# A change to a kernel

A Trainium2 kernel in raw Bass. Each change is traced through the code before it is run; then its result is given, and at the end why.

## The inputs

From the reference program:

~~~python
D_MODEL = 1024
BATCH = 1
SEQ = 512
DEPTH = 2
GRID_W = 64
CTX_LEN = 256
HEAD_DIM = 64
A_HEADS = D_MODEL // 128
A_KV_HEADS = A_HEADS // 4
A_GROUP = A_HEADS // A_KV_HEADS
B_HEADS = D_MODEL // 256
B_VDIM = 2 * HEAD_DIM
A_WIDTH = A_HEADS * HEAD_DIM
B_WIDTH = B_HEADS * B_VDIM
D_MIX = A_WIDTH + B_WIDTH
A_Q = A_HEADS * HEAD_DIM
A_KV = A_KV_HEADS * HEAD_DIM
B_QK = B_HEADS * 2 * HEAD_DIM
B_V = B_HEADS * B_VDIM
COL_SIZES = (A_Q, A_KV, A_KV, B_QK, B_QK, B_V)
D_IN = sum(COL_SIZES)
D_FF = ((8 * D_MODEL // 3 + 127) // 128) * 128
CONV_W = 3
Q_BLOCK = 128
ROPE_THETA = 10000.0
EPS = 1e-6
kernel_name = "hybrid_gqa_diffattn_convffn_dit"
_drawn_inputs = setup_inputs
def setup_inputs(seed: int = 0) -> dict:
    key = jax.random.key(seed)
    ks = jax.random.split(key, 24)
    f32 = jnp.float32
    nrm = lambda k, shape, s: jax.random.normal(k, shape, f32) * s
    return {
        "x": nrm(ks[0], (BATCH, SEQ, D_MODEL), 1.0),
        "c": nrm(ks[1], (BATCH, D_MODEL), 1.0),
        "ctx": nrm(ks[2], (BATCH, CTX_LEN, D_MODEL), 1.0),
        "c_ctx": nrm(ks[3], (D_MODEL,), 1.0),
        "w_ada": nrm(ks[4], (DEPTH, D_MODEL, 6 * D_MODEL), 0.3 * D_MODEL ** -0.5),
        "b_ada": nrm(ks[5], (DEPTH, 6 * D_MODEL), 0.02),
        "g_attn": 1.0 + nrm(ks[6], (DEPTH, D_MODEL), 0.02),
        "w_in": nrm(ks[7], (DEPTH, D_MODEL, D_IN), D_MODEL ** -0.5),
        "g_qa": 1.0 + nrm(ks[8], (DEPTH, HEAD_DIM), 0.02),
        "g_ka": 1.0 + nrm(ks[9], (DEPTH, HEAD_DIM), 0.02),
        "lam_q1": nrm(ks[10], (DEPTH, HEAD_DIM), 0.1),
        "lam_k1": nrm(ks[11], (DEPTH, HEAD_DIM), 0.1),
        "lam_q2": nrm(ks[12], (DEPTH, HEAD_DIM), 0.1),
        "lam_k2": nrm(ks[13], (DEPTH, HEAD_DIM), 0.1),
        "g_sub": 1.0 + nrm(ks[14], (DEPTH, B_VDIM), 0.02),
        "w_o": nrm(ks[15], (DEPTH, D_MIX, D_MODEL), D_MIX ** -0.5),
        "g_ffn": 1.0 + nrm(ks[16], (DEPTH, D_MODEL), 0.02),
        "w_up": nrm(ks[17], (DEPTH, D_MODEL, 2 * D_FF), D_MODEL ** -0.5),
        "conv_w": nrm(ks[18], (DEPTH, CONV_W, 2 * D_FF), CONV_W ** -0.5),
        "conv_b": nrm(ks[19], (DEPTH, 2 * D_FF), 0.02),
        "w_down": nrm(ks[20], (DEPTH, D_FF, D_MODEL), D_FF ** -0.5),
        "g_final": 1.0 + nrm(ks[21], (D_MODEL,), 0.02),
    }
def setup_inputs(seed=0):
    import zlib
    import numpy as np
    out = dict(_drawn_inputs(seed))
    spreads = {}
    factors = {'g_attn': 8.0,
     'g_qa': 8.0,
     'g_ka': 8.0,
     'lam_q1': 8.0,
     'lam_k1': 8.0,
     'lam_q2': 4.483,
     'lam_k2': 3.747,
     'g_sub': 8.0,
     'g_ffn': 8.0,
     'conv_b': 8.0,
     'g_final': 2.742}
    for name, (base, spread) in spreads.items():
        noise = np.random.default_rng([zlib.crc32(name.encode()), seed]).standard_normal(out[name].shape)
        drawn = base * np.exp(spread * noise) if base else spread * noise
        out[name] = __import__('jax').numpy.asarray(drawn.astype(out[name].dtype))
    for name, factor in factors.items():
        out[name] = (out[name] * factor).astype(out[name].dtype)
    return out
~~~

## The kernel

This version passes the check below. Parts that the changes do not touch are left out, as marked.

~~~python
import math
from contextlib import ExitStack
import concourse.bass as bass
from concourse import mybir
D = 1024
DEPTH = 2
SEQ, CTX = 512, 256
TOK = SEQ + CTX
GRID_W = 64
P = 128
HD = 64
KT = D // P
A_HEADS, A_KV, B_HEADS = D // 128, D // 512, D // 256
FF_TILES = ((8 * D // 3 + 127) // 128)
EPS = 1e-6
SCALE = HD ** -0.5
N_ADA = 6 * KT
UNIT = 1024
PARTS = [8, 8, FF_TILES - 16]
IN_TILES = 3 * A_HEADS // 4 + 3 * B_HEADS
FIRST_TILES = 2
B_TILE = 6
HEAD_ROWS = 2 * (B_TILE - 1)
LAYER_UNITS = IN_TILES + KT + 2 * FF_TILES + len(PARTS) * KT
N_UNITS = DEPTH * LAYER_UNITS
RAW, RING = 2, 4
PROBS = 8
TURNS = 2
K_STEP = {0: 2, 1: 4}
FIRST_ADA = 2 * KT
FIRST_GROUP = 4
# ... lines 32 to 37 stand in the diff
S_GATTN = S_BADA + DEPTH * N_ADA
S_GFFN = S_GATTN + DEPTH * KT
S_GFIN = S_GFFN + DEPTH * KT
S_CONV = S_GFIN + KT
S_GSUB = S_CONV + DEPTH * 2 * FF_TILES * 4
S_GQ = S_GSUB + DEPTH
S_GK = S_GQ + DEPTH
S_SEL = S_GK + DEPTH
S_C = S_SEL + 5 * HEAD_ROWS
S_END = S_C + 2 * KT
LAM_COLS = DEPTH * 4 * HD
def token_groups(l):
    return [(0, SEQ), (SEQ, TOK)] if l < DEPTH - 1 else [(0, SEQ)]
def unit0(l):
    return l * LAYER_UNITS
def in_unit(l, u):
    return unit0(l) + u
def wo_unit(l):
    return unit0(l) + IN_TILES
def up_unit(l, part):
    return wo_unit(l) + KT + sum(2 * n + KT for n in PARTS[:part])
def down_unit(l, part):
    return up_unit(l, part) + 2 * PARTS[part]
def bank_of(c):
    return 2 * ((c % LAYER_UNITS - IN_TILES) % 4)
def unit_runs(a, b):
    runs = []
    while a < b:
        n = (b - a) // RING
        runs.append((a, RING, n) if n else (a, b - a, 1))
        a += runs[-1][1] * runs[-1][2]
    return runs
def evac_index(n):
    l, r = divmod(n, LAYER_UNITS)
    return l * (LAYER_UNITS - IN_TILES) + r - IN_TILES
def unit_kind(u):
    if u < B_TILE:
        return "kv"[u] if u < FIRST_TILES else "q"
    return "kvq"[(u - B_TILE) % 3]
def unit_groups(l, u):
    return token_groups(l) if unit_kind(u) == "q" else [(0, SEQ), (SEQ, TOK)]
def unit_banks(u):
    return {0: (0, 1), 1: (2, 3), 2: (4, 5), 3: (6, 7), 4: (0, 1), 5: (2, 3), 6: (0, 1)}.get(u, (7, 7))
def mixing_plan(l, counts):
    ops = []
# ... lines 83 to 89 left out
    for g, j, half in a_order:
        t0 = groups[g][0] + half * 256
        items.append(dict(kind="A", g=g, j=j, t0=t0, t1=t0 + 256, lanes=4))
# ... lines 93 to 116 left out
    for y in units:
# ... lines 118 to 120 left out
        else:
            w = windows[(u - B_TILE) // 3]
            at = spread(*w, 4)[(u - B_TILE) % 3:][:1] * 3
            step = (w[1] - w[0]) / 3
            at = [w[0] + step * ((u - B_TILE) % 3 + f) for f in (0, .5, 1)]
# ... lines 126 to 162 left out
    def rope(y):
        u = y["u"]
        before = rope_free.get(u < 12)
        y["temps"] = None
        if u >= 12 and not before:
            y["temps"] = [it for it in items if it["kind"] == "A"][-1]["S"][-1]
# ... lines 169 to 257 left out
    def home(y):
# ... lines 259 to 261 left out
        elif b == 1:
            last = [it for it in items if it["kind"] == "A" and it["j"] == 2][-1]
# ... lines 264 to 268 left out
    def attention(it):
# ... lines 270 to 339 left out
        for j, kt in enumerate(it["kt"]):
# ... lines 341 to 355 left out
            if j == 0:
                need += [prev_item["done"]] if prev_item else plan["FM"]
# ... lines 358 to 368 left out
        it["done"] = it["OC"]
        if not B:
            it["OA"] = op("DVE", "OA", .68, n + .9, [it["OC"]], it=it)
            it["done"] = it["OA"]
# ... lines 373 to 426 left out
def backbone(nc, x_in, cc_in, small_in, lam_in, tab_in, sel_in, first_in, ada_in, w_in, out, x_spill):
# ... lines 428 to 434 left out
    KB = 1024
    R_X = base
    R_H = R_X + 32 * KB
    R_QKV = R_H + 48 * KB
    R_O = R_QKV + 54 * KB
# ... lines 440 to 443 left out
    def place(name, shape, dt, offset):
        return nc.alloc_sbuf_tensor_at(name, shape, dt, offset=offset)
# ... lines 446 to 452 left out
    x_sb = place("x_sb", [P, KT, TOK], f32, R_X)
    p_sb = place("p_sb", [P, PROBS, TOK], f32, R_X)
    pt_hi = [place(f"pt_hi{i}", [P, SEQ], f32r, R_X + (24 + 4 * i) * KB) for i in range(TURNS)]
    pt_lo = [place(f"pt_lo{i}", [P, SEQ], f32r, R_X + (26 + 4 * i) * KB) for i in range(TURNS)]
    ka_hi = place("ka_hi", [P, TOK], f32r, R_QKV)
    ka_lo = place("ka_lo", [P, TOK], f32r, R_QKV + 3 * KB)
    va = place("va", [P, TOK // P, 2, 2, HD], f32r, R_QKV + 6 * KB)
    qa_hi = [place(f"qa_hi{j}", [P, TOK], f32r, R_QKV + (12 + 6 * j) * KB) for j in range(4)]
    qa_lo = [place(f"qa_lo{j}", [P, TOK], f32r, R_QKV + (15 + 6 * j) * KB) for j in range(4)]
    a_raw = [place(f"a_raw{u}", [P, TOK], f32, R_QKV + (36 + 3 * u) * KB) for u in range(B_TILE)]
    a_sq = [place(f"a_sq{i}", [P, TOK], f32, R_X + (12 + 3 * i) * KB) for i in range(2)]
    sel_rows = place("sel_rows", [HEAD_ROWS, 5, P], f32, R_X + 18 * KB)
    head_r = place("head_r", [HEAD_ROWS, TOK], f32, R_X + 20 * KB + 512)
    b_home = [36, 12, 36, 12]
    kb_hi = [place(f"kb_hi{b}", [P, TOK], f32r, R_QKV + (b_home[b] + 0) * KB) for b in range(B_HEADS)]
    kb_lo = [place(f"kb_lo{b}", [P, TOK], f32r, R_QKV + (b_home[b] + 3) * KB) for b in range(B_HEADS)]
    qb_hi = [place(f"qb_hi{b}", [P, TOK], f32r, R_QKV + (b_home[b] + 6) * KB) for b in range(B_HEADS)]
    qb_lo = [place(f"qb_lo{b}", [P, TOK], f32r, R_QKV + (b_home[b] + 9) * KB) for b in range(B_HEADS)]
    vb_hi = [place(f"vb_hi{b}", [P, TOK // P, P], f32r, R_QKV + (b_home[b] + 12) * KB) for b in range(B_HEADS)]
    vb_lo = [place(f"vb_lo{b}", [P, TOK // P, P], f32r, R_QKV + (b_home[b] + 15) * KB) for b in range(B_HEADS)]
    ptmp = [place(f"ptmp{i}", [P, TOK], f32, R_QKV + (30 + 3 * i) * KB) for i in range(2)]
    b_raw = [place(f"b_raw{i}", [P, TOK], f32, R_O + (18 + 3 * i) * KB) for i in range(2)]
    rope_at = [R_O + 12 * KB, R_QKV]
    straight = [place(f"straight{i}", [P, SEQ], f32, rope_at[i]) for i in range(2)]
    swapped = [place(f"swapped{i}", [P, SEQ], f32, rope_at[i] + 2 * KB) for i in range(2)]
    c_bc = place("c_bc", [P, 2, D], f32, R_X + 24 * KB)
    sqsum = place("sqsum", [P, TOK], f32, R_QKV + 48 * KB)
    h_hi = place("h_hi", [P, KT, TOK], f32r, R_H)
    h_lo = place("h_lo", [P, KT, TOK], f32r, R_H + 24 * KB)
    y_sb = place("y_sb", [P, KT, SEQ], f32, R_H)
    osq = place("osq", [P, 2, TOK], f32, R_QKV + 48 * KB)
    oh = place("oh", [P, KT, TOK], f32r, R_QKV)
    ol = place("ol", [P, KT, TOK], f32r, R_QKV + 24 * KB)
    a_hi = place("a_hi", [P, 8, TOK], f32r, R_QKV)
    a_lo = place("a_lo", [P, 8, TOK], f32r, R_QKV + 24 * KB)
    o_sb = place("o_sb", [P, KT, TOK], f32, R_O)
    conv_g = place("conv_g", [P, TOK], f32, R_O)
    conv_v = place("conv_v", [P, TOK], f32, R_O + 3 * KB)
    sqt = place("sqt", [P, 2, TOK], f32, R_O)
    ht = place("ht", [P, 2, TOK], f32, R_O + 6 * KB)
    ada_first = place("ada_first", [P, FIRST_ADA, D], f32, R_H)
    mod_row = place("mod_row", [2, FIRST_ADA * P], f32, R_QKV + 20 * KB)
    ada_b = [place(f"ada_b{i}", [P, D], f32, R_O + (14 + 4 * i) * KB) for i in range(2)]
    ada_junk = place("ada_junk", [P, D], bf16, R_O + 12 * KB)
    ada_lead = [place(f"ada_lead{i}", [P, D], f32, R_QKV + (28 + 4 * i) * KB) for i in range(2)]
    junk_lead = place("junk_lead", [P, D], bf16, R_O + 16 * KB)
    ada_mid = place("ada_mid", [P, MID_SLOTS, D], f32, R_H)
    lamv = place("lamv", [P, DEPTH, 4, HD], f32, R_O)
    w_raw = place("w_raw", [P, RAW, UNIT], f32, R_W)
    w_hi = place("w_hi", [P, RING, UNIT], f32r, R_W + 8 * KB)
    w_lo = place("w_lo", [P, RING, UNIT], f32r, R_W + 24 * KB)
    tabs = place("tabs", [P, 2, SEQ], f32, R_TAB)
    sm = small("sm", [P, S_END])
    mod = small("mod", [P, 2, DEPTH * N_ADA])
    ada_sum = small("ada_sum", [P, 2, 4])
    gs1 = small("gs1", [P, 2, KT])
    gs2 = small("gs2", [P, 2, KT])
    silu_cols = small("silu_cols", [P, KT, 2])
    eps = small("eps", [P, 1])
    zero = small("zero", [P, 1])
    act_scrap = small("act_scrap", [P, 1])
    lamw = small("lamw", [P, 4])
    nlam = small("nlam", [P, DEPTH])
    gsub = small("gsub", [P, DEPTH])
    gq_scaled = small("gq_scaled", [P, DEPTH])
    nb = small("nb", [P, 8])
    rs = small("rs", [P, 8])
    ri = small("ri", [P, 8])
    rl = small("rl", [P, 8])
    n_sd = small("n_sd", [P, 24])
    n_r = small("n_r", [P, 24])
    assert at[0] <= nc.sbuf_usable_end, (at[0], nc.sbuf_usable_end)
    def ada_place(c, i=0):
        if isinstance(i, int) and c < 3 * KT:
            return ada_lead[c % 2], c_bc, junk_lead
        return ada_b[c % 2], c_bc, ada_junk
    def raw_of(y):
        return a_raw[y["u"]] if y["u"] < B_TILE else b_raw[y["u"] % 2]
    def halves_of(y):
        u = y["u"]
        if u == 0:
            return ka_hi, ka_lo
        if u < B_TILE:
            return qa_hi[u - FIRST_TILES], qa_lo[u - FIRST_TILES]
        b = (u - B_TILE) // 3
        return (kb_hi[b], kb_lo[b]) if y["what"] == "k" else (qb_hi[b], qb_lo[b])
    ident = sm[:, S_IDENT:S_IDENT + P]
    ones = sm[:, S_ONES:S_ONES + P]
    ctx = ExitStack()
    with ctx:
        ps = ctx.enter_context(nc.psum_tensor("ps", [P, 8, 512], f32))
        def sem(name):
            return ctx.enter_context(nc.semaphore(name))
        small_loaded = sem("small_loaded")
        x_loaded = sem("x_loaded")
        c_loaded = sem("c_loaded")
        c_ready = sem("c_ready")
        silu_cols_done = sem("silu_cols_done")
        mod_row_done = sem("mod_row_done")
        mod_row_copied = sem("mod_row_copied")
        first_mod_done = sem("first_mod_done")
        ada_loaded = [sem("ada_loaded0"), sem("ada_loaded1")]
        first_ada_loaded = [sem(f"first_ada_loaded{i}") for i in range(FIRST_ADA // FIRST_GROUP)]
        ada_used = sem("ada_used")
        w_loaded = [sem("w_loaded0"), sem("w_loaded1")]
        w_hi_done = sem("w_hi_done")
        w_lo_done = sem("w_lo_done")
        unit_done = sem("unit_done")
        proj_done = sem("proj_done")
        proj_copied = sem("proj_copied")
        squared = sem("squared")
        swapped_done = sem("swapped_done")
        straight_done = sem("straight_done")
        swapped_scaled = sem("swapped_scaled")
        roped_done = sem("roped_done")
        head_ss_done = sem("head_ss_done")
        head_sd_done = sem("head_sd_done")
        head_r_done = sem("head_r_done")
        head_spread = sem("head_spread")
        head_normed = sem("head_normed")
        qk_hi_done = sem("qk_hi_done")
        qk_lo_done = sem("qk_lo_done")
# ... lines 575 to 579 left out
        mid_loaded = [sem(f"mid_loaded{i}") for i in range((MID_END - MID_ADA) // ADA_GROUP)]
# ... lines 581 to 618 left out
        class Steps:
            def __init__(self, eng, s):
                self.eng, self.s, self.n, self.i, self.per, self.k = eng, s, 0, 0, 0, 0
            def mark(self, ins):
                self.k += 1
                ins.then_inc(self.s, 1)
            def wait(self):
                self.eng.wait_ge(self.s, self.i * self.per + (self.n + self.k))
            def __call__(self, ins):
                self.mark(ins)
# ... lines 629 to 645 left out
        def wait_output(e, it):
            if it["kind"] == "A":
# ... lines 648 to 674 left out
        def _(sp):
# ... lines 676 to 679 left out
            def load_ada(c, i=0, first=False):
                if not first:
                    sp.wait_ge(ada_used, 4 * i + (c - 1))
                sp.dma_start(ada_place(c, i)[0][:, :], ada_in[4 * i + c, :, :]).then_inc(ada_loaded[c % 2], 16)
            def load_c(dst=c_bc):
                sp.dma_start(dst[:, :, :].rearrange("p a k -> p (a k)"),
                             cc_in.partition_broadcast(P)).then_inc(c_loaded, 16)
# ... lines 687 to 724 left out
            def load_mid(g):
                first = g * ADA_GROUP
                b = slice(first % MID_SLOTS, first % MID_SLOTS + ADA_GROUP)
                a = slice(MID_ADA + first, MID_ADA + first + ADA_GROUP)
                if first >= MID_SLOTS:
                    sp.wait_ge(ada_used, MID_ADA + first + ADA_GROUP - MID_SLOTS)
                sp.dma_start(ada_mid[:, b, :], ada_in[a, :, :].rearrange("a p k -> p a k")).then_inc(mid_loaded[g], 16)
            sp.wait_ge(proj_done, plans[0]["units"][-1]["P"][-1]["no"])
            n_mid = (MID_END - MID_ADA) // ADA_GROUP
            for g in range(MID_SLOTS // ADA_GROUP):
# ... lines 735 to 737 left out
            for d in range(RAW, KT):
                load_unit(wo_unit(0) + RING + d)
                if d < RAW + n_mid - MID_SLOTS // ADA_GROUP:
                    load_mid(MID_SLOTS // ADA_GROUP + d - RAW)
# ... lines 742 to 766 left out
        def _(pool):
# ... lines 768 to 780 left out
            def mixing(plan):
                for x in plan["order"]["POOL"]:
                    if x["kind"] == "WL":
                        split_unit(x["c"])
                    elif x["kind"] == "R1":
# ... lines 786 to 790 left out
                        elif y["temps"]:
                            for done in scores_done:
                                pool.wait_ge(done, y["temps"]["no"])
                        nc.gpsimd.tensor_tensor(straight[home][:, :], raw_of(y)[:, 0:SEQ], tabs[:, 0, :], ALU.mult) \
                            .then_inc(straight_done, 1)
                    elif x["kind"] == "R2":
# ... lines 797 to 799 left out
                        nc.gpsimd.tensor_tensor(swapped[home][:, :], swapped[home][:, :], tabs[:, 1, :], ALU.mult) \
                            .then_inc(swapped_scaled, 1)
                    else:
# ... lines 803 to 809 left out
                        nc.gpsimd.tensor_tensor(buf, buf, ri[:, r:r + 1].broadcast_to([P, k]),
                                                ALU.mult).then_inc(scaled_done, 1)
# ... lines 812 to 818 left out
        def _(pe):
# ... lines 820 to 851 left out
            def mixing(plan):
# ... lines 853 to 939 left out
                def values(x):
# ... lines 941 to 950 left out
                    if it["kind"] == "A":
# ... lines 952 to 1093 left out
        def _(act):
            A = nc.scalar.activation
            step = Steps(act, act_step)
            def unit_hi(c, i=0):
# ... lines 1098 to 1100 left out
                A(w_hi[:, c % RING, :], w_raw[:, c % RAW, :], ACT.Copy).then_inc(w_hi_done, 1)
            def stats_sd(s, cols, width, n):
# ... lines 1103 to 1108 left out
                A(n_sd[:, 0:cols], ps[:, 5, 0:cols], ACT.Sqrt, bias=eps[:, :], scale=1.0 / width).then_inc(sd_done, 1)
            def norm_hi(j):
# ... lines 1111 to 1114 left out
                stats_sd(("norm", j), n_tiles(groups), D, j)
                if j == len(norms) - 1:
                    return
                if j == 0:
                    for n in range(RAW, RING):
                        unit_hi(n)
                    for g in range(FIRST_ADA // FIRST_GROUP):
                        act.wait_ge(mod_row_done, g + 1)
                        width = FIRST_GROUP * P
                        A(mod_row[:, g * width:(g + 1) * width], ps[0:2, g, 0:width], ACT.Copy) \
                            .then_inc(mod_row_copied, 1)
                for k in range(KT):
                    for g, (t0, t1) in enumerate(groups):
                        n = hs + k * len(groups) + g
                        act.wait_ge(ht_done, n + 1)
                        A(h_hi[:, k, t0:t1], ht[:, k % 2, t0:t1], ACT.Identity,
                          bias=mod[:, g, l * N_ADA + sh + k:l * N_ADA + sh + k + 1]).then_inc(h_hi_done, 1)
            def sqrt_table():
                A(act_scrap[:, :], sm[:, 0:1], ACT.Sqrt)
            def square_x(d, j, groups, i=0):
                T = groups[-1][1]
                n = KT * j + d
                if not (isinstance(i, int) and n < 2):
                    act.wait_ge(sqsum_done, 4 * i + (n - 1))
                A(sqt[:, d % 2, 0:T], x_sb[:, 4 * i + d, 0:T], ACT.Square).then_inc(sq_done, 1)
            def mixing(plan):
                l, units = plan["l"], plan["units"]
                def evacuate(x):
# ... lines 1143 to 1151 left out
                    if y["what"] == "v" or (y["what"] == "k" and y["u"] >= B_TILE):
                        ins = A(dst, src, ACT.Copy)
                    elif y["u"] >= B_TILE:
                        ins = A(dst, src, ACT.Copy, scale=SCALE)
                    else:
                        gain = gq_scaled[:, l:l + 1] if y["what"] == "q" else sm[:, S_GK + l:S_GK + l + 1]
                        ins = A(dst, src, ACT.Identity, bias=zero[:, :], scale=gain)
                    ins.then_inc(proj_copied, 1)
                def square(x):
# ... lines 1161 to 1165 left out
                    A(a_sq[x["place"] % 2][:, t0:t1], ps[:, x["bank"], 0:t1 - t0], ACT.Square).then_inc(squared, 1)
                def high(x):
                    y = x["y"]
                    n = y["width"]
                    if y["u"] < B_TILE:
                        act.wait_ge(head_normed, y["FM"]["no"])
                        if y["u"] >= 4 and l == 0:
                            act.wait_ge(ada_used, 3 * KT)
# ... lines 1174 to 1177 left out
                    A(halves_of(y)[0][:, 0:n], raw_of(y)[:, 0:n], ACT.Copy).then_inc(qk_hi_done, 1)
# ... lines 1179 to 1188 left out
                def values_hi(x):
# ... lines 1190 to 1193 left out
                    if y["u"] < B_TILE:
                        ins = A(va[:, k0:k1, :, 0, :], src.rearrange("p (k m d) -> p k m d", m=2, d=HD), ACT.Copy)
                    else:
                        wait_home(y)
                        ins = A(vb_hi[(y["u"] - B_TILE) // 3][:, k0:k1, :], src.rearrange("p (k d) -> p k d", d=P), ACT.Copy)
                    ins.then_inc(v_hi_done, 1)
                def exponentials(x):
# ... lines 1201 to 1217 left out
                    A(dst, src, ACT.Exp, bias=nb[:, sid % 8:sid % 8 + 1],
                      accum_out=rs[:, sid % 8:sid % 8 + 1]).then_inc(exp_done, 1)
                def turned_hi(x):
# ... lines 1221 to 1225 left out
                    elif l == 0:
                        act.wait_ge(ada_used, 3 * KT)
                    A(pt_hi[tid % TURNS][:, 0:n], ps[:, 4 + tid % TURNS, 0:n], ACT.Copy).then_inc(pt_hi_done, 1)
                def output(x):
                    it, n = x["it"], x["it"]["cols"]
                    act.wait_ge(pv_done, x["V"]["no"])
                    if it["kind"] == "A":
                        r = slice(HD * (it["j"] % 2), HD * (it["j"] % 2) + HD)
                        dst = o_sb[r, it["j"] // 2:it["j"] // 2 + 3:2, it["t0"]:it["t1"]]
                        A(dst, ps[0:HD, 6, 0:n].rearrange("p (m t) -> p m t", m=2), ACT.Copy).then_inc(o_copied, 1)
                    else:
# ... lines 1237 to 1240 left out
                        A(o_sb[:, 4 + it["j"], it["t0"]:it["t1"]], ps[:, 6, 0:n], ACT.Copy).then_inc(o_copied, 1)
                for x in plan["order"]["ACT"]:
# ... lines 1243 to 1245 left out
                    elif kind == "SD":
                        act.wait_ge(head_ss_done, last_no(plan["ST"]))
                        src = ps[0:HEAD_ROWS, 4:6, :].rearrange("p a b -> p (a b)")[:, 0:TOK]
                        A(head_r[:, :], src, ACT.Sqrt, bias=eps[0:HEAD_ROWS, :], scale=1.0 / HD).then_inc(head_sd_done, 1)
# ... lines 1250 to 1252 left out
                        square(x)
                    elif kind == "HI":
                        high(x)
                    elif kind == "VH":
                        values_hi(x)
                    elif kind == "EX":
                        exponentials(x)
                    elif kind == "HT":
                        turned_hi(x)
                    else:
                        output(x)
            act.wait_ge(small_loaded, 32)
            A(silu_cols[:, :, :].rearrange("p k s -> p (k s)"), sm[:, S_C:S_C + 2 * KT], ACT.Silu) \
                .then_inc(silu_cols_done, 1)
            act.wait_ge(lam_sum, 1)
            A(lamw[:, :], lamw[:, :], ACT.Exp).then_inc(lam_exp, 1)
            sqrt_table()
            act.wait_ge(x_loaded, 16)
            for d in range(KT):
                square_x(d, 0, norms[0])
            for n in range(RAW):
                unit_hi(n)
            norm_hi(0)
            act.wait_ge(c_loaded, 16)
            A(c_bc[:, :, :], c_bc[:, :, :], ACT.Silu).then_inc(c_ready, 1)
            for l in range(DEPTH):
                groups = token_groups(l)
                T = groups[-1][1]
                mixing(plans[l])
                last_item = plans[l]["items"][-1]
                act.wait_ge(pv_done, last_item["V"][-1]["no"])
                if l == 0:
                    act.dma_start(x_sb[:, :, :], x_in).then_inc(x_loaded, 16)
                else:
                    act.wait_ge(x_spilled, 16)
                    act.dma_start(x_sb[:, :, 0:SEQ], x_spill).then_inc(x_loaded, 16)
                def output_hi(k):
                    for g, (t0, t1) in enumerate(groups):
                        A(oh[:, k, t0:t1], o_sb[:, k, t0:t1], ACT.Copy).then_inc(o_hi_done, 1)
                sqrt_table()
                act.wait_ge(o_copied, last_item["OC"]["no"])
                for b in range(B_HEADS):
                    if b >= 2:
                        act.wait_ge(ss_done, 1 + (B_HEADS + 2) * l + b - 1)
                    A(osq[:, b % 2, 0:T], o_sb[:, 4 + b, 0:T], ACT.Square).then_inc(osq_done, 1)
# ... lines 1298 to 1311 stand in the diff
                    square_x(d, 2 * l + 1, groups)
                norm_hi(2 * l + 1)
                for part, n in enumerate(PARTS):
                    pair0 = l * FF_TILES + sum(PARTS[:part])
                    A(act_scrap[:, :], sm[:, 0:1], ACT.Silu)
                    def pairs(i, part=part, pair0=pair0, groups=groups, T=T, l=l):
                        for half in range(2):
                            for gv, buf in enumerate((conv_g, conv_v)):
                                c = up_unit(l, part) + 2 * half + gv
                                wcol = S_CONV + (l * 2 * FF_TILES + gv * FF_TILES + sum(PARTS[:part]) + half) * 4
                                wait_unit(act, c, i)
                                act.wait_ge(a_lo_done, 2 * i + (pair0 + half + 1))
                                for g, (t0, t1) in enumerate(groups):
                                    ins = A(buf[:, t0:t1], ps[:, bank_of(c) + g, 0:t1 - t0], ACT.Identity,
                                            bias=sm[:, bass.ds(8 * i + (wcol + 3), 1)],
                                            scale=sm[:, bass.ds(8 * i + (wcol + 1), 1)])
                                ins.then_inc(conv_started, 1)
                                unit_hi(c + RING, i)
                            act.wait_ge(bank_read, 4 * i + (evac_index(up_unit(l, part) + 2 * half) + 1))
                            A(conv_g[:, 0:T], conv_g[:, 0:T], ACT.Silu).then_inc(silu_done, 1)
                            act.wait_ge(prod_done, 2 * i + (pair0 + half + 1))
                            A(a_hi[:, 2 * i + half, 0:T], conv_g[:, 0:T], ACT.Copy).then_inc(a_hi_done, 1)
                    step.loop(n // 2, 0, pairs)
                    last_part = part == len(PARTS) - 1
                    if last_part:
                        sqrt_table()
                    for d in range(KT):
                        c = down_unit(l, part) + d
                        if c + RING < N_UNITS:
                            unit_hi(c + RING)
                        if last_part:
                            act.wait_ge(bank_read, evac_index(c) + 1)
                            square_x(d, 2 * l + 2, norms[2 * l + 2])
                if l == 0:
                    act.wait_ge(bank_read, evac_index(down_unit(0, len(PARTS) - 1) + KT - 1) + 1)
                    act.dma_start(x_spill, x_sb[:, :, 0:SEQ]).then_inc(x_spilled, 16)
                norm_hi(2 * l + 2)
                if l == 0:
                    act.wait_ge(x_spilled, 16)
            for k in range(KT):
                act.wait_ge(y_done, k + 1)
                act.dma_start(out[:, k, :], y_sb[:, k, :]).then_inc(stored, 16)
            act.wait_ge(stored, 16 * KT)
        @block.vector
        def _(dve):
            V = nc.vector
            step = Steps(dve, dve_step)
            def ada_tile(c, streams, i, dst):
                buf, silu_c, junk = ada_place(c, i)
                if isinstance(i, int) and MID_ADA <= c < MID_END:
                    dve.wait_ge(mid_loaded[(c - MID_ADA) // ADA_GROUP], 16)
                    w = ada_mid[:, (c - MID_ADA) % MID_SLOTS, :]
                else:
                    loads = c - FIRST_ADA if c < MID_ADA else c - FIRST_ADA - (MID_END - MID_ADA)
                    dve.wait_ge(ada_loaded[c % 2], 32 * i + 16 * (loads // 2 + 1))
                    w = buf[:, :]
                if not isinstance(i, int) or c > 0:
                    dve.wait_ge(ada_used, 4 * i + c)
                for s in range(streams):
                    ins = V.tensor_tensor_reduce(junk[:, :], w, silu_c[:, s, :], 1.0, 0.0, ALU.mult, ALU.add,
                                                 dst(s))
                    if s == streams - 1:
                        ins.then_inc(ada_used, 1)
                    else:
                        step(ins)
# ... lines 1377 to 1382 stand in the diff
                    step(V.tensor_tensor(mod[:, s, a:b], mod[:, s, a:b], sm[:, S_BADA + a:S_BADA + b], ALU.add))
            def first_modulation():
                dve.wait_ge(first_mod_done, FIRST_ADA // FIRST_GROUP)
                for s in range(2):
                    src = ps[:, 4, 0:2 * FIRST_ADA].rearrange("p (c s) -> p c s", s=2)[:, :, s]
                    step(V.tensor_tensor(mod[:, s, 0:FIRST_ADA], src, sm[:, S_BADA:S_BADA + FIRST_ADA], ALU.add))
                V.memset(zero[:, :], 0.0).then_inc(ada_used, FIRST_ADA)
                norm_gains(gs1, KT, S_GATTN)
            def norm_gains(gs, scale_at, gain, streams=2):
                for s in range(streams):
                    step(V.scalar_tensor_tensor(gs[:, s, :], mod[:, s, scale_at:scale_at + KT], 1.0,
                                                sm[:, gain:gain + KT], ALU.add, ALU.mult))
            def stats_scales(s, cols, banks_of):
                no = stat_index(s) + 1
                dve.wait_ge(sd_done, no)
                V.reciprocal(n_r[:, 0:cols], n_sd[:, 0:cols]).then_inc(scales_done, 1)
            def add_squares(d, j, groups, i=0):
                T = groups[-1][1]
                dve.wait_ge(sq_done, 4 * i + (KT * j + d + 1))
                if not (isinstance(i, int) and d == 0):
                    dve.wait_ge(sqsum_done, KT * j + d)
                    V.tensor_tensor(sqsum[:, 0:T], sqsum[:, 0:T], sqt[:, d % 2, 0:T], ALU.add).then_inc(sqsum_done, 1)
                else:
                    V.tensor_copy(sqsum[:, 0:T], sqt[:, d % 2, 0:T]).then_inc(sqsum_done, 1)
            def norm(j):
                groups = norms[j]
                s = ("norm", j)
                nt = n_tiles(groups)
                _, hs = norm_counts(j)
                l = j // 2
                gs = gs1 if j % 2 == 0 else gs2
                sh = 0 if j % 2 == 0 else 3 * KT
                final = j == len(norms) - 1
                stats_scales(s, nt, None)
                if j == 0:
                    first_modulation()
                def lo(k, g):
                    t0, t1 = groups[g]
                    dve.wait_ge(h_hi_done, hs + k * len(groups) + g + 1)
                    V.scalar_tensor_tensor(h_lo[:, k, t0:t1], ht[:, k % 2, t0:t1], mod[:, g, l * N_ADA + sh + k:l * N_ADA + sh + k + 1],
                                           h_hi[:, k, t0:t1].bitcast(f32), ALU.add, ALU.subtract).then_inc(h_lo_done, 1)
                dve.wait_ge(spread_done, stat_base(s) + nt)
                for k in range(KT):
                    for g, (t0, t1) in enumerate(groups):
                        scale = sm[:, S_GFIN + k:S_GFIN + k + 1] if final else gs[:, g, k:k + 1]
                        if final:
                            dst, done = y_sb[:, k, t0:t1], y_done
                        else:
                            dst, done = ht[:, k % 2, t0:t1], ht_done
                            if k >= 2:
                                dve.wait_ge(h_lo_done, hs + (k - 2) * len(groups) + g + 1)
                        V.scalar_tensor_tensor(dst, x_sb[:, k, t0:t1], scale, ps[:, 6 + g, 0:t1 - t0],
                                               ALU.mult, ALU.mult).then_inc(done, 1)
# ... lines 1436 to 1441 left out
            def mixing(plan):
                l, units = plan["l"], plan["units"]
                def swap(x):
# ... lines 1445 to 1448 left out
                    elif y["temps"]:
                        for done in scores_done:
                            dve.wait_ge(done, y["temps"]["no"])
                    V.stream_shuffle(swapped[y["u"] >= 12][:, :], raw_of(y)[:, 0:SEQ],
                                     list(range(16, 32)) + list(range(16))).then_inc(swapped_done, 1)
                def roped(x):
# ... lines 1455 to 1458 left out
                    V.tensor_tensor(raw_of(y)[:, 0:SEQ], straight[home][:, :], swapped[home][:, :], ALU.add) \
                        .then_inc(roped_done, 1)
                def normed(x):
# ... lines 1462 to 1465 left out
                    for g, (t0, t1) in enumerate(y["groups"]):
                        ins = V.tensor_tensor(raw_of(y)[:, t0:t1], raw_of(y)[:, t0:t1],
                                              ps[:, y["SP"]["banks"][g], 0:t1 - t0], ALU.mult)
                    ins.then_inc(head_normed, 1)
# ... lines 1470 to 1501 left out
                def combine(x):
# ... lines 1503 to 1506 left out
                    step(V.tensor_scalar(rl[:, c], ri[:, c], nlam[:, l:l + 1], rs[:, first], ALU.mult, ALU.mult))
                    buf = p_sb[:, it["slots"][x["lane"]], 0:k]
                    V.scalar_tensor_tensor(buf, ptmp[x["tmp"]][:, 0:k], rl[:, c], buf, ALU.mult, ALU.add) \
# ... lines 1510 to 1516 left out
                def output_add(x):
# ... lines 1518 to 1521 left out
                    V.tensor_tensor(dst, ps[HD:P, 6, 0:n].rearrange("p (m t) -> p m t", m=2), dst, ALU.add) \
                        .then_inc(o_added, 1)
                for x in plan["order"]["DVE"]:
                    kind = x["kind"]
                    if kind == "ada":
                        if x["c"] == 2 * KT:
                            dve.wait_ge(c_ready, 1)
                        ada_straight(x["c"], x["c"] + 1)
# ... lines 1530 to 1538 left out
                    elif kind == "LO":
                        low(x)
                    elif kind == "VL":
                        values_lo(x)
                    elif kind == "MX":
                        maximum(x)
                    elif kind == "RC":
                        reciprocal(x)
                    elif kind == "CB":
                        combine(x)
                    elif kind == "LOT":
                        turned_lo(x)
                    else:
                        output_add(x)
            step.mark(V.memset(eps[:, :], EPS))
            V.memset(zero[:, :], 0.0).then_inc(a_lo_done, 1)
            dve.wait_ge(small_loaded, 32)
            for l in range(DEPTH):
                for n in range(2):
                    step(V.tensor_tensor_reduce(ht[:, 0, 0:HD],
                                                lamv[:, l, 2 * n, :], lamv[:, l, 2 * n + 1, :], 1.0, 0.0,
                                                ALU.mult, ALU.add, lamw[:, 2 * l + n:2 * l + n + 1]))
            V.tensor_scalar(gsub[:, 0:1], sm[:, S_GSUB:S_GSUB + 1], 1.0 - LAM_INIT[0], None, ALU.mult) \
                .then_inc(lam_sum, 1)
            step(V.tensor_scalar(gsub[:, 1:2], sm[:, S_GSUB + 1:S_GSUB + 2], 1.0 - LAM_INIT[1], None, ALU.mult))
            step(V.tensor_scalar(gq_scaled[:, :], sm[:, S_GQ:S_GQ + DEPTH], SCALE, None, ALU.mult))
            dve.wait_ge(lam_exp, 1)
            for l in range(DEPTH):
                step(V.tensor_tensor(nlam[:, l:l + 1], lamw[:, 2 * l + 1:2 * l + 2], lamw[:, 2 * l:2 * l + 1],
                                     ALU.subtract))
                step(V.tensor_scalar(nlam[:, l:l + 1], nlam[:, l:l + 1], -LAM_INIT[l], None, ALU.add))
            for d in range(KT):
                add_squares(d, 0, norms[0])
            norm(0)
            for l in range(DEPTH):
                groups = token_groups(l)
                T = groups[-1][1]
                nt = n_tiles(groups)
                mixing(plans[l])
                s = ("sub", l)
                def o_lo(k):
                    for g, (t0, t1) in enumerate(groups):
                        dve.wait_ge(o_hi_done, sub_oh[l] + k * len(groups) + g + 1)
                        V.tensor_tensor(ol[:, k, t0:t1], o_sb[:, k, t0:t1], oh[:, k, t0:t1].bitcast(f32),
                                        ALU.subtract).then_inc(o_lo_done, 1)
# ... lines 1584 to 1590 stand in the diff
                                                     ps[:, 6 + g, 0:t1 - t0], ALU.mult, ALU.mult)
                    ins.then_inc(o_normed, 1)
                    if b >= 1:
                        o_lo(4 + b - 1)
                o_lo(KT - 1)
                def update(c, gate, x_col):
                    wait_unit(dve, c)
                    for g, (t0, t1) in enumerate(groups):
                        xs = x_sb[:, x_col, t0:t1]
                        ins = V.scalar_tensor_tensor(xs, ps[:, bank_of(c) + g, 0:t1 - t0],
                                                     mod[:, g, l * N_ADA + gate + x_col:l * N_ADA + gate + x_col + 1],
                                                     xs, ALU.mult, ALU.add)
                    ins.then_inc(bank_read, 1)
# ... lines 1604 to 1619 stand in the diff
                    ada0 = 5 * KT + 2 * sum(PARTS[:part]) + (KT if part else 0)
                    def pairs(i, part=part, pair0=pair0, l=l, groups=groups, T=T, ada0=ada0):
                        for half in range(2):
                            for gv, buf in enumerate((conv_g, conv_v)):
                                c = up_unit(l, part) + 2 * half + gv
                                wcol = S_CONV + (l * 2 * FF_TILES + gv * FF_TILES + sum(PARTS[:part]) + half) * 4
                                dve.wait_ge(conv_started, 4 * i + (2 * (pair0 + half) + gv + 1))
                                for tap in range(2):
                                    w = wcol + 2 * tap
                                    for g, (t0, t1) in enumerate(groups):
                                        dst = buf[:, t0 + 1:t1] if tap == 0 else buf[:, t0:t1 - 1]
                                        n_ = t1 - t0
                                        src = ps[:, bank_of(c) + g, 0:n_ - 1] if tap == 0 else \
                                            ps[:, bank_of(c) + g, 1:n_]
                                        ins = V.scalar_tensor_tensor(dst, src, sm[:, bass.ds(8 * i + w, 1)], dst,
                                                                     ALU.mult, ALU.add)
                                        if tap == 0 or g < len(groups) - 1:
                                            step.mark(ins)
                                    if tap == 0:
                                        step.wait()
                                ins.then_inc(bank_read, 1)
                            dve.wait_ge(silu_done, 2 * i + (pair0 + half + 1))
                            dve.wait_ge(bank_read, 4 * i + (evac_index(c) + 1))
                            V.tensor_tensor(conv_g[:, 0:T], conv_g[:, 0:T], conv_v[:, 0:T], ALU.mult) \
                                .then_inc(prod_done, 1)
                            dve.wait_ge(a_hi_done, 2 * i + (pair0 + half + 1))
                            V.tensor_tensor(a_lo[:, 2 * i + half, 0:T], conv_g[:, 0:T],
                                            a_hi[:, 2 * i + half, 0:T].bitcast(f32), ALU.subtract).then_inc(a_lo_done, 1)
                            if l == 0:
                                for j in range(2):
                                    a = ada0 + 2 * half + j
                                    ada_tile(a, 2 if part == 0 else 1, i,
                                             lambda s: ada_sum[:, s, 2 * half + j:2 * half + j + 1])
                        if l == 0:
                            dve.wait_ge(ada_used, 4 * i + (ada0 + 4))
                            for s in range(2 if part == 0 else 1):
                                step(V.tensor_copy(mod[:, s, bass.ds(4 * i + ada0, 4)], ada_sum[:, s, :]))
                    per = 2 * 2 * (len(groups) + len(groups) - 1)
                    if l == 0:
                        per += 6 if part == 0 else 1
                    step.loop(n // 2, per, pairs)
                    if l == 0 and part == 0:
                        add_bias(5 * KT, N_ADA)
                    for d in range(KT):
                        c = down_unit(l, part) + d
                        update(c, 5 * KT, d)
                        if l == 0 and part == 0:
                            ada_straight(ada0 + 2 * n + d, ada0 + 2 * n + d + 1)
                        if part == len(PARTS) - 1:
                            add_squares(d, 2 * l + 2, norms[2 * l + 2])
                            if l == 0 and d % 2 == 1:
                                ada_straight(ada0 + 2 * n + d // 2, ada0 + 2 * n + d // 2 + 1, streams=1)
                if l == 0:
                    add_bias(N_ADA, N_ADA + 2 * KT)
                    add_bias(N_ADA + 2 * KT, 2 * N_ADA, streams=1)
                    norm_gains(gs1, N_ADA + KT, S_GATTN + KT)
                    norm_gains(gs2, N_ADA + 4 * KT, S_GFFN + KT, streams=1)
                norm(2 * l + 2)
_OUT_SHAPE = (P, KT, SEQ)
def kernel(x, c, ctx, c_ctx, w_ada, b_ada, g_attn, w_in, g_qa, g_ka, lam_q1, lam_k1, lam_q2, lam_k2,
# ... lines 1680 to 1706 left out
    sm[:, S_GATTN:S_GFFN] = feature_cols(g_attn).reshape(P, -1)
    sm[:, S_GFFN:S_GFIN] = feature_cols(g_ffn).reshape(P, -1)
# ... lines 1709 to 1723 left out
    ada = np.ascontiguousarray(np.asarray(w_ada).transpose(0, 2, 1).reshape(DEPTH * N_ADA, P, D))
# ... lines 1725 to 1754 left out
    return y.transpose(1, 0, 2).reshape(D, SEQ).T.reshape(1, SEQ, D)
~~~

## The check

Each version is built for the chip and then run in the instruction-level simulator with its race detector on. The run must end, and the outputs must be finite and agree with the reference within bounds. A version can fail by a data race, a semaphore race, a deadlock, NaN or inf, wrong values, a read of memory that it has not written, or a refusal by the build. The simulator fills memory that was never written with NaN and refuses most reads of bytes that still belong to an earlier tile.

## Change 1, to the kernel above

~~~diff
--- before.py
+++ after.py
@@ -32,6 +32,7 @@
 ADA_GROUP = 2
 MID_ADA, MID_END = 3 * KT, 5 * KT
 MID_SLOTS = 12
+MID_EARLY = 8
 LAM_INIT = [0.8 - 0.6 * math.exp(-0.3 * l) for l in range(DEPTH)]
 S_IDENT, S_ONES = 0, 128
 S_BADA = 256
@@ -1298,14 +1299,14 @@
                     if b >= 1:
                         output_hi(b - 1)
                 output_hi(B_HEADS - 1)
+                if l == 0:
+                    act.wait_ge(c_loaded, 32)
+                    A(c_bc[:, :, :], c_bc[:, :, :], ACT.Silu).then_inc(c_ready, 1)
+                    sqrt_table()
                 stats_sd(("sub", l), B_HEADS * n_tiles(groups), B_HEADS * 32, l)
                 for k in range(4, KT):
                     act.wait_ge(o_normed, sub_sq[l] + k - 3)
                     output_hi(k)
-                if l == 0:
-                    act.wait_ge(c_loaded, 32)
-                    A(c_bc[:, :, :], c_bc[:, :, :], ACT.Silu).then_inc(c_ready, 1)
-                    sqrt_table()
                 for d in range(KT):
                     act.wait_ge(bank_read, evac_index(wo_unit(l) + d) + 1)
                     unit_hi(wo_unit(l) + d + RING)
@@ -1377,6 +1378,15 @@
             def ada_straight(a, b, streams=2):
                 for c in range(a, b):
                     ada_tile(c, streams, 0, lambda s: mod[:, s, c:c + 1])
+            def ada_stream(c, s):
+                dve.wait_ge(mid_loaded[(c - MID_ADA) // ADA_GROUP], 16)
+                dve.wait_ge(ada_used, c)
+                ins = V.tensor_tensor_reduce(ada_junk[:, :], ada_mid[:, (c - MID_ADA) % MID_SLOTS, :], c_bc[:, s, :],
+                                             1.0, 0.0, ALU.mult, ALU.add, mod[:, s, c:c + 1])
+                if s == 1:
+                    ins.then_inc(ada_used, 1)
+                else:
+                    step(ins)
             def add_bias(a, b, streams=2):
                 dve.wait_ge(ada_used, b)
                 for s in range(streams):
@@ -1584,7 +1594,11 @@
                 for k in range(4):
                     o_lo(k)
                 stats_scales(s, B_HEADS * nt, None)
+                if l == 0:
+                    dve.wait_ge(c_ready, 2)
                 for b in range(B_HEADS):
+                    if l == 0:
+                        ada_stream(MID_ADA + b // 2, b % 2)
                     dve.wait_ge(spread_done, stat_base(s) + (b + 1) * nt)
                     for g, (t0, t1) in enumerate(groups):
                         ins = V.scalar_tensor_tensor(o_sb[:, 4 + b, t0:t1], o_sb[:, 4 + b, t0:t1], gsub[:, l:l + 1],
@@ -1604,16 +1618,17 @@
                 dve.wait_ge(x_loaded, 16 * (l + 2))
                 if l == 0:
                     add_bias(2 * KT, 3 * KT)
+                    ada_straight(MID_ADA + 2, MID_ADA + MID_EARLY)
                 for d in range(KT):
                     update(wo_unit(l) + d, 2 * KT, d)
+                    if l == 0:
+                        done = MID_ADA + MID_EARLY + 2 * d
+                        if done < MID_END:
+                            ada_straight(done, done + 2)
+                        if done + 2 == MID_END:
+                            add_bias(3 * KT, 5 * KT)
+                            norm_gains(gs2, 4 * KT, S_GFFN)
                     add_squares(d, 2 * l + 1, groups)
-                    if l == 0:
-                        if d == 0:
-                            dve.wait_ge(c_ready, 2)
-                        ada_straight(MID_ADA + 2 * d, MID_ADA + 2 * d + 2)
-                if l == 0:
-                    add_bias(3 * KT, 5 * KT)
-                    norm_gains(gs2, 4 * KT, S_GFFN)
                 norm(2 * l + 1)
                 for part, n in enumerate(PARTS):
                     pair0 = l * FF_TILES + sum(PARTS[:part])
~~~

### Trace

1. The diff, in its order.
   - A constant `MID_EARLY = 8`.
   - ACT, layer 0: the wait `c_loaded, 32`, the in-place Silu of `c_bc` with its `c_ready` increment, and `sqrt_table()` move from after the `output_hi(4..7)` loop to before `stats_sd(("sub", l), ...)`.
   - DVE: a new function `ada_stream(c, s)` reads `ada_mid` and `c_bc`, and writes `ada_junk` and one column of `mod`. It steps at s=0 and increments `ada_used` at s=1.
   - DVE, sub-norm: layer 0 waits `c_ready, 2`, then calls `ada_stream(MID_ADA + b // 2, b % 2)` at the head of each b trip.
   - DVE, wo loop: `ada_straight(26, 32)` runs before the loop, two tiles follow each of the updates d=0..3, and bias and `norm_gains(gs2)` run at d=3, before `add_squares`. The old block with its `c_ready` wait goes.

2. Tile coverage. MID_ADA = 24 and MID_END = 40. The b trips give (24,0), (24,1), (25,0), (25,1), then 26..31. In the loop, `done = 32 + 2*d` gives 32,33 / 34,35 / 36,37 / 38,39. At d=3, done + 2 = 40, so the bias runs once. At d=4, done = 40 is skipped. Every tile is computed once for both streams.

3. Does the `ada_used` count still hold? `first_modulation` adds 16 and tiles 16..23 bring it to 24. `ada_stream(24, 0)` waits 24, and (24,1) waits 24 and makes 25. (25,0) waits 25, and (25,1) makes 26. `ada_tile(26)` waits 26. At 40, `add_bias(24, 40)` waits 40. The counts agree.

4. Does a slot load deadlock? `load_mid(6)` has first = 12 and waits `ada_used` 24+12+2-12 = 26, reached by the end of the b loop. `load_mid(7)` waits 28, reached before the wo loop. On SP, `load_mid(6)` follows `load_unit(wo+6)` and `load_mid(7)` follows `load_unit(wo+7)`. With two raw slots these need units wo+4 and wo+5 split, and ACT reaches those splits after updates d=0 and d=1. DVE first needs group 6 (tile 36, index 12) after update d=2 and group 7 after update d=3. The body of `load_unit` is left out, but with RAW = 2 each need comes after its supply. No cycle shows here.

5. Does moving `add_squares` behind the tiles block ACT? `square_x(2)` waits `sqsum_done` 4i + 9, supplied by `add_squares(0)`. That follows tiles 32 and 33, which are in groups loaded early. ACT's split of wo+4 precedes its `square_x(0)`. This closes.

6. The moved Silu. `c_bc` lies at R_X + 24..32 KB, over `pt_hi` and `pt_lo`. `x_sb` takes 8*768*4 = 24 KB, so it stops short of it. ACT has waited `pv_done` of the last item and `c_loaded` 32. The second `load_c` call is in omitted lines, and no printed line makes it depend on the sub-norm outputs. `c_ready` becomes 2 before `stats_sd`, so DVE's wait `c_ready, 2` after `stats_scales` is reachable. The Sqrt of `stats_sd` comes after `sqrt_table()`. This closes on the printed lines.

7. Operands of the new instruction. The op is the same `V.tensor_tensor_reduce` that `ada_tile` issues, with [P, 1024] inputs and a bf16 junk output. `mid_loaded[0]` covers tiles 24 and 25. The `mod` columns 24 and 25 are written before `add_bias` reads them. The operands are legal and their sources are written.

8. Where does the junk go, and what lives there at that time? `ada_junk = place("ada_junk", [P, D], bf16, R_O + 12 * KB)` covers 1024*2 bytes, that is R_O + 12..14 KB. `o_sb` is `[P, KT, TOK]` f32 at R_O, with rows of 768*4 = 3 KB. So `o_sb[:, 4, :]` starts at exactly R_O + 12 KB, and the junk covers `o_sb[:, 4, 0:512]`. The old code first wrote this junk for tile 24 in the wo loop, after every `output_hi` and `o_lo` had read `o_sb`. The new code writes it inside the sub-norm, where `o_sb[:, 4]` is still live.

9. Trip b=0. `ada_stream(24, 0)` stores bf16 products over `o_sb[:, 4, 0:512]`. The ACT Square of that row precedes the `sd_done` that DVE has waited on, so this write is after the row's earlier readers. The step counter covers it. Then `V.scalar_tensor_tensor(o_sb[:, 4 + b, t0:t1], o_sb[:, 4 + b, t0:t1], ...)` normalises product bits in place of attention output. The values are already wrong for the first B head in tokens 0..511. `o_normed` is then incremented.

10. Trip b=1. ACT, on `o_normed`, runs `output_hi(4)`: `A(oh[:, 4, 0:512], o_sb[:, 4, 0:512], ACT.Copy)`. DVE runs `ada_stream(24, 1)`, whose waits are `mid_loaded[0]` ≥ 16 and `ada_used` ≥ 24. Both were already met in trip 0. Does anything hold this write until ACT has read? DVE's wait on `o_hi_done` for k=4 is inside `o_lo(4)`, which comes at the end of trip b=1, after the junk write. No printed wait in between names ACT's read; `spread_done` for b=1 comes after the write too. The DVE write of R_O + 12..14 KB and the ACT read of the same bytes are therefore unordered.

11. The same trip on DVE alone. The (24,1) junk write increments `ada_used` to 25, and nobody waits for 25 before `o_lo(4)` reads `o_sb[:, 4, 0:512]`. The first wait for 25 is in `ada_stream(25, 0)`, at b=2. The Trainium skill's Vector engine page states that the pipeline drain does not make a same-engine read-after-write safe without a semaphore. One DVE op stands between them in program order, but no wait on that write does.

12. Trips b=2 and b=3 repeat the junk write. Row 4 has been waited for by then through `o_hi_done` in `o_lo(4)`, so ACT's read is closed. Rows 5..7 start at R_O + 15 KB, beyond the junk.

13. Forecast. The counts, slots and moved Silu hold. The alias of `ada_junk` with `o_sb[:, 4, 0:512]` does not. It gives wrong values and also an unordered pair between ACT's `output_hi(4)` and DVE's `ada_stream(24, 1)`. The race exists on every schedule because no wait joins the two, and a race detector meets it before outputs can be compared. A data race is expected first, with wrong values as the fallback.

Verdict before the run: it fails with a data race (chance of passing: 3 in 100).

### Result

The version read memory that it had not written, or went out of bounds.

~~~text
RuntimeError: Attempt to read data for sbuf tensor o_sb_118 (id: 75) accessed memory that's potentially conflicting with
  - ada_junk_127 (line 446, 
~~~

## Trying a fix

Step 8 found this: the refused read is of `o_sb` (`o_sb_118`, id 75), whose row 4 `ada_stream` overwrites through `ada_junk` (`ada_junk_127`) at `R_O + 12 * KB`. The list is cut after "line 446". The junk needs bytes dead once `sd_done` is reached: `osq[:, 1]`.

~~~diff
--- before.py
+++ after.py
@@ -499,4 +499,5 @@
     junk_lead = place("junk_lead", [P, D], bf16, R_O + 16 * KB)
     ada_mid = place("ada_mid", [P, MID_SLOTS, D], f32, R_H)
+    junk_early = place("junk_early", [P, D], bf16, R_QKV + 51 * KB)
     lamv = place("lamv", [P, DEPTH, 4, HD], f32, R_O)
     w_raw = place("w_raw", [P, RAW, UNIT], f32, R_W)
@@ -1382,5 +1383,5 @@
                 dve.wait_ge(mid_loaded[(c - MID_ADA) // ADA_GROUP], 16)
                 dve.wait_ge(ada_used, c)
-                ins = V.tensor_tensor_reduce(ada_junk[:, :], ada_mid[:, (c - MID_ADA) % MID_SLOTS, :], c_bc[:, s, :],
+                ins = V.tensor_tensor_reduce(junk_early[:, :], ada_mid[:, (c - MID_ADA) % MID_SLOTS, :], c_bc[:, s, :],
                                              1.0, 0.0, ALU.mult, ALU.add, mod[:, s, c:c + 1])
                 if s == 1:
~~~

`junk_early` covers `R_QKV` + 51 to 53 KB, past `oh`, `ol` and `sqsum` and inside the 54 KB region. It lies on `osq[:, 1]`, whose readers should be finished before `sd_done`; the wait inside `stats_sd` is left out. Tiles from 26 on still use `ada_junk`, but by then `o_lo` has waited for ACT's copies. No count changes. The left-out second `load_c` and SP order remain the main risk of a hidden deadlock. Chance of passing: 85 in 100.

The patched version passed the check.

The run confirms that the refused read is gone and that the moved work passes with its junk on `osq[:, 1]`; the patched version was not run on a chip. The patch takes the early junk off `o_sb` and keeps every part of the change. That `osq`'s readers finish before `sd_done` rests on the left-out wait in `stats_sd`; the pass agrees but does not print it. No other printed place needs mending.

## Why change 1 failed

The deciding rule is the stated check's: most reads under one name are refused while their bytes belong to another. Before the change, the mid tiles wrote junk only after `o_lo(KT - 1)`, when `o_sb` was no longer needed.

A chip would be harmed (not run): by the code, the attention output is overwritten before it is normalised.

The trace in hindsight. Steps 8 and 9 reached the cause. Step 13 went wrong in its forecast: "A data race is expected first, with wrong values as the fallback." It weighed the race only against the final outputs. It never asked what the simulator does at the trip b=0 read from step 9. That read comes a trip before the ACT and DVE pair of step 10, so the refused read ranks first.

The pair in step 10 is a second real fault on the printed waits (not run). The patched version does not have it, because its early junk lies outside `o_sb`.

Step 11 miscounts. Layer 0 has two groups, so two normalising ops, not one, stand between `ada_stream(24, 1)` and `o_lo(4)`. The Trainium skill's Vector engine page reports that one intervening DVE op removed the stale read in its measurement. The sure damage there is that `o_lo(4)` would read overwritten bytes, not stale ones.

To carry over. When an instruction with a throwaway output moves earlier, compute that output's byte range against every buffer live at the new place. If they overlap, and the moved write is ordered after the earlier users of those bytes and before the first later read of them under the other name, take that read, unless that name writes them again before it, as the likely failure the simulator meets first, ahead of any race in a later trip.
